# A change to a kernel

A Trainium2 kernel in raw Bass. Each change is traced through the code before it is run; then its result is given, and at the end why.

## The inputs

From the reference program:

~~~python
D_MODEL = 1024
BATCH = 1
SEQ = 512
DEPTH = 1
N_META = 16
DN_HEADS = 8
DN_HEAD_DIM = 128
DN_WIDTH = DN_HEADS * DN_HEAD_DIM
DN_CONV = 4
CHUNK = 64
SC_WIDTH = D_MODEL
SC_CONV = 3
D_FF = -(-8 * D_MODEL // (3 * 256)) * 256
EPS = 1e-6
PROJ_WIDTHS = (DN_WIDTH, DN_WIDTH, DN_WIDTH, DN_WIDTH, DN_HEADS, DN_HEADS,
               SC_WIDTH, SC_WIDTH, SC_WIDTH, D_MODEL, D_MODEL)
IN_WIDTH = sum(PROJ_WIDTHS)
kernel_name = "hybrid_gdn_shortconv_meta_block"
_drawn_inputs = setup_inputs
def setup_inputs(seed: int = 0) -> dict:
    key = jax.random.key(seed)
    ks = jax.random.split(key, 20)
    f32 = jnp.float32
    def nrm(k, shape, scale):
        return jax.random.normal(k, shape, f32) * scale
    def gain(k, shape):
        return 1.0 + 0.02 * jax.random.normal(k, shape, f32)
    dt = jnp.exp(jax.random.uniform(ks[5], (DEPTH, DN_HEADS), f32, np.log(1e-3), np.log(1e-1)))
    return {
        "x": nrm(ks[0], (BATCH, SEQ, D_MODEL), 1.0),
        "meta_tokens": nrm(ks[1], (N_META, D_MODEL), 1.0),
        "norm1": gain(ks[2], (DEPTH, D_MODEL)),
        "w_in": nrm(ks[3], (DEPTH, D_MODEL, IN_WIDTH), D_MODEL ** -0.5),
        "conv_qkv": nrm(ks[4], (DEPTH, DN_CONV, 3 * DN_WIDTH), DN_CONV ** -0.5),
        "a_log": jnp.log(jax.random.uniform(ks[6], (DEPTH, DN_HEADS), f32, 1.0, 16.0)),
        "dt_bias": dt + jnp.log(-jnp.expm1(-dt)),
        "o_norm": gain(ks[7], (DEPTH, DN_HEAD_DIM)),
        "w_dn_out": nrm(ks[8], (DEPTH, DN_WIDTH, D_MODEL), DN_WIDTH ** -0.5),
        "conv_sc": nrm(ks[9], (DEPTH, SC_CONV, SC_WIDTH), SC_CONV ** -0.5),
        "w_sc_out": nrm(ks[10], (DEPTH, SC_WIDTH, D_MODEL), SC_WIDTH ** -0.5),
        "w_o": nrm(ks[11], (DEPTH, D_MODEL, D_MODEL), D_MODEL ** -0.5),
        "norm2": gain(ks[12], (DEPTH, D_MODEL)),
        "w_gate_up": nrm(ks[13], (DEPTH, D_MODEL, 2 * D_FF), D_MODEL ** -0.5),
        "w_down": nrm(ks[14], (DEPTH, D_FF, D_MODEL), D_FF ** -0.5),
        "final_norm": gain(ks[15], (D_MODEL,)),
    }
def setup_inputs(seed=0):
    import zlib
    import numpy as np
    out = dict(_drawn_inputs(seed))
    spreads = {}
    factors = {'norm1': 2.668, 'o_norm': 28.74, 'norm2': 13.072, 'final_norm': 8.188}
    for name, (base, spread) in spreads.items():
        noise = np.random.default_rng([zlib.crc32(name.encode()), seed]).standard_normal(out[name].shape)
        drawn = base * np.exp(spread * noise) if base else spread * noise
        out[name] = __import__('jax').numpy.asarray(drawn.astype(out[name].dtype))
    for name, factor in factors.items():
        out[name] = (out[name] * factor).astype(out[name].dtype)
    return out
~~~

## The kernel

This version passes the check below. Parts that the changes do not touch are left out, as marked.

~~~python
from contextlib import ExitStack
import concourse.bass as bass
from concourse import mybir
D = 1024
T = 512
META = 16
L = META + T
HALF = L // 2
HEADS = 8
FF = 2816
KT = D // 128
FT = FF // 128
NJ = T // 128
EPS = 1e-6
LEVELS = [2, 4, 8, 16, 32, 64]
META_LEVELS = 3
BLOCKS = [(kind, h) for h in range(HEADS) for kind in ("q", "k", "v", "z", "c", "u", "b")]
BLOCKS += [(kind, m) for m in range(KT) for kind in ("gb", "sc")]
BLOCKS += [("ga", 0)] + [x for m in range(KT - 1) for x in (("ga", m + 1), ("dn", m))] + [("dn", KT - 1)]
BLOCKS += [("wo", m) for m in range(KT)]
BLOCKS += [(kind, m) for m in range(FT) for kind in ("gate", "up")]
MAIN = len(BLOCKS)
DOWN = FT * KT // 8
STREAM = MAIN + DOWN
AT = {b: n for n, b in enumerate(BLOCKS)}
WIDE = ("q", "k", "v", "c", "u")
CONV = ("q", "k", "v", "u")
STEPS = 28
PRE = 20
DELTA_FROM = 4
NORM1, NORM2, NORMF = 0, 8, 16
CQKV = 24
CSC = CQKV + 24 * 4
ONORM = CSC + 8 * 3
ALOG = ONORM + 1
DTB = ALOG + 8
NSMALL = DTB + 8
CI, CONE, CTRI, CREV, CLEV = 0, 1, 2, 3, 4
NCONST = CLEV + 1 + len(LEVELS)
GATES = [b for b in BLOCKS if b[0] in ("gb", "ga")]
DOWN_ENDS = {MAIN + (FT * m + FT - 1) // 8 + 1: m for m in range(KT)}
def conv_number(kind, h):
    return 4 * h + CONV.index(kind)
def gate_number(kind, m):
    return GATES.index((kind, m))
def hybrid_block_kernel(nc, h_t, w_stream, w_ba, small, consts, out):
    f32 = mybir.dt.float32
    f32r = mybir.dt.float32r
    ALU = mybir.AluOpType
    ACT = mybir.ActivationFunctionType
    ctx = ExitStack()
    with ctx:
        def sem(name):
            return ctx.enter_context(nc.semaphore(name))
        def sb(name, shape, dt=f32, where=ctx):
            return where.enter_context(nc.sbuf_tensor(name, shape, dt))
        bank = [ctx.enter_context(nc.psum_tensor(f"bank{i}", [128, 512], f32)) for i in range(8)]
        big = [bank[0:2], bank[2:4]]
        dbank = bank[4:8]
        cst = sb("cst", [128, NCONST, 128])
        ident, ones, tri, rev = (cst[:, c, :] for c in (CI, CONE, CTRI, CREV))
        sm = sb("sm", [128, NSMALL])
        w_raw = sb("w_raw", [128, 3, 1024])
        w_hi = sb("w_hi", [128, 2, 1024], f32r)
# ... lines 65 to 69 left out
        x_hi = sb("x_hi", [128, KT, L], f32r, mix_mem)
        x_lo = sb("x_lo", [128, KT, L], f32r, mix_mem)
        yb_hi = sb("yb_hi", [128, KT, T], f32r, mix_mem)
        yb_lo = sb("yb_lo", [128, KT, T], f32r, mix_mem)
        h_in = sb("h_in", [128, KT, L], f32, mix_mem)
        raw = sb("raw", [128, 2, 3 + L], f32, mix_mem)
        cv = sb("cv", [128, 2, L], f32, mix_mem)
# ... lines 77 to 80 left out
        qkv = sb("qkv", [128, 3, L], f32, mix_mem)
        zs = sb("zs", [128, 2, T], f32, mix_mem)
        tile4 = [128, NJ, 128]
        xt = sb("xt", [128, 2, NJ, 128], f32, mix_mem)
        xd = sb("xd", tile4, f32, mix_mem)
# ... lines 86 to 110 left out
        wba = sb("wba", [128, KT * 16], f32, mix_mem)
        wba_hi = sb("wba_hi", [128, KT, 16], f32r, mix_mem)
        wba_lo = sb("wba_lo", [128, KT, 16], f32r, mix_mem)
# ... lines 114 to 120 left out
        mkdec = sb("mkdec", [META, 128], f32, mix_mem)
        mvb = sb("mvb", [META, 128], f32, mix_mem)
        mvnew = wba[0:META, :]
        sq1, xnf = qkv, cv
        rs1 = cbuf
        mixb = h_in
        mix_mem.close()
        ffn_mem = ctx.enter_context(ExitStack())
        f_hi = sb("f_hi", [128, FT, T], f32r, ffn_mem)
# ... lines 130 to 139 left out
        const_in, small_in, ba_in = sem("const_in"), sem("small_in"), sem("ba_in")
# ... lines 141 to 144 left out
        xlo_even, q_squared, k_squared, km_sums, km_copied, k_sums, q_sums, mt_ready, u_updated, t_updated = (
            sem(n) for n in ("xlo_even", "q_squared", "k_squared", "km_sums", "km_copied", "k_sums", "q_sums", "mt_ready",
                             "u_updated", "t_updated"))
        rs1_ready, k_root, q_root, o_root = (sem(n) for n in ("rs1_ready", "k_root", "q_root", "o_root"))
# ... lines 149 to 151 left out
        block_done = sem("block_done")
        x_squared, x_sums, xn_ready, xhi_ready, xlo_ready = (
            sem(n) for n in ("x_squared", "x_sums", "xn_ready", "xhi_ready", "xlo_ready"))
        zeroed = sem("zeroed")
        wba_hi_ready, wba_ready, ba_done, eb_ready, az_ready, ln_ready, g_ready, cums_done, exps_ready, tokens_ready = (
            sem(n) for n in ("wba_hi_ready", "wba_ready", "ba_done", "eb_ready", "az_ready", "ln_ready", "g_ready",
                             "cums_done", "exps_ready", "tokens_ready"))
# ... lines 159 to 161 left out
        yb_ready, ybhi_ready, yblo_ready = sem("yb_ready"), sem("ybhi_ready"), sem("yblo_ready")
        qk_squared, v_turned, diag_ready, vb_ready, qk_sums, gc_spread = (
            sem(n) for n in ("qk_squared", "v_turned", "diag_ready", "vb_ready", "qk_sums", "gc_spread"))
        q_ready, k_ready, egc_ready, dif_ready, xd_ready = (
            sem(n) for n in ("q_ready", "k_ready", "egc_ready", "dif_ready", "xd_ready"))
# ... lines 167 to 186 left out
        def cols(ap, b, which):
            return ap.rearrange("p (g two b) -> p g two b", two=2, b=b)[:, :, which, :]
        def flat(t):
            return t[:, :, :].rearrange("p j c -> p (j c)")
        def per_chunk(t, h, first=0, n=NJ):
            return t[:, first:first + n, h].unsqueeze(2).broadcast_to([128, n, 128])
        def all_chunks(m):
            return m.unsqueeze(1).broadcast_to([128, NJ, 128])
        def wait_result_read(engine, kind, m):
            if kind in ("q", "k", "v"):
                engine.wait_ge(raw_ready, 3 * m + ("q", "k", "v").index(kind) + 1)
            elif kind in ("gb", "ga"):
                engine.wait_ge(ge_ready, gate_number(kind, m) + 1)
            else:
                engine.wait_ge({"z": zs_ready, "c": c_ready, "u": c_used, "b": yb_ready, "sc": mixb_ready, "dn": dn_gated,
                                "wo": h1_ready, "gate": tg_ready, "up": f_ready}[kind], m + 1)
        def wait_gate_used(engine, i):
            kind, m = GATES[i]
            engine.wait_ge({"gb": mixb_ready, "ga": dn_gated}[kind], m + 1)
        block = ctx.enter_context(nc.Block())
        @block.sync
        def _(sp):
            for part in range(4):
                sp.dma_start(h_in[:, 2 * part:2 * part + 2, :], h_t[:, 2 * part:2 * part + 2, :]).then_inc(h_loaded[part], 16)
            for n in range(STREAM):
                if n >= 3:
                    sp.wait_ge(wlo_ready, 2 * (n - 2))
                sp.dma_start(w_raw[:, n % 3, :], w_stream[n, :, :]).then_inc(w_in[n % 3], 16)
            for m in range(KT):
                sp.wait_ge(y_ready, m + 1)
                sp.dma_start(out[:, m, :], h1[:, m, :]).then_inc(stored, 16)
            sp.wait_ge(stored, 16 * KT)
        @block.gpsimd
        def _(pool):
            chain = [0]
            def link(ins):
                chain[0] += 1
                ins.then_inc(pool_chain, 1)
                pool.wait_ge(pool_chain, chain[0])
            def mult(to, a, b):
                return nc.gpsimd.tensor_tensor(to, a, b, ALU.mult)
            nc.gpsimd.memset(raw[:, :, 0:3], 0.0)
            nc.gpsimd.memset(eps[:, 0:1], EPS)
            nc.gpsimd.memset(eps[:, 1:2], 128 * EPS)
            nc.gpsimd.memset(mpb[:, :, :], 0.0).then_inc(zeroed, 1)
            def split_weights(n, half):
                at = slice(512 * half, 512 * half + 512)
                pool.wait_ge(whi_ready, 2 * n + half + 1)
                if n >= 2:
                    pool.wait_ge(block_done, n - 1)
                nc.gpsimd.tensor_tensor(w_lo[:, n % 2, at], w_raw[:, n % 3, at], w_hi[:, n % 2, at].bitcast(f32),
                                        ALU.subtract).then_inc(wlo_ready, 1)
            split_weights(0, 0)
            split_weights(0, 1)
            for k in range(1, KT, 2):
                pool.wait_ge(xhi_ready, k + 1)
                nc.gpsimd.tensor_tensor(x_lo[:, k, :], xnf[:, k % 2, 0:L], x_hi[:, k, :].bitcast(f32),
                                        ALU.subtract).then_inc(xlo_ready, 1)
            def delta_steps():
                for h in range(-1, HEADS):
                    for step in range(0 if h >= 0 else PRE, STEPS):
                        if step == 0:
                            pool.wait_ge(a_ready, h + 1)
                            mult(alev[:, 0, :, :], am[:, :, :], all_chunks(cst[:, CLEV + 1, :])).then_inc(alev_ready, 1)
                        if step == 1:
                            nc.gpsimd.memset(cols(flat(pb[:, 0, :, :]), LEVELS[0], 0), 0.0).then_inc(pb_cleared, 1)
                            pool.wait_ge(ma_ready, h + 1)
                            link(mult(mt[:, :], ma[:, :], cst[0:META, CLEV, 0:META]))
                            nc.gpsimd.tensor_tensor(mt[:, :], ident[0:META, 0:META], mt[:, :], ALU.subtract)
                            for l in range(META_LEVELS):
                                ins = mult(malev[:, l, :], ma[:, :], cst[0:META, CLEV + 1 + l, 0:META])
                            ins.then_inc(mt_ready, 1)
                        if step == 2:
                            mult(alev[:, 1, :, :], am[:, :, :], all_chunks(cst[:, CLEV + 2, :])).then_inc(alev_ready, 1)
                            nc.gpsimd.memset(cols(flat(pb[:, 1, :, :]), LEVELS[1], 0), 0.0).then_inc(pb_cleared, 1)
                        if step == 3:
                            pool.wait_ge(q_ready, h + 1)
                            pool.wait_ge(egc_ready, h + 1)
                            mult(flat(qdec), flat(eg), qkv[:, 0, META:L]).then_inc(qdec_ready, 1)
                        if 4 <= step <= 10 and step % 2 == 0:
                            l = (step - 4) // 2
                            pool.wait_ge(du_done, len(LEVELS) * h + l + 1)
                            nc.gpsimd.memset(cols(flat(pb[:, l % 2, :, :]), LEVELS[l + 2], 0), 0.0).then_inc(pb_cleared, 1)
                            mult(alev[:, l % 2, :, :], am[:, :, :], all_chunks(cst[:, CLEV + 3 + l, :])).then_inc(alev_ready, 1)
                        if step == 22 and h + 1 < HEADS:
                            pool.wait_ge(tokens_ready, 1)
                            if h >= 0:
                                pool.wait_ge(ds_done, (NJ - 1) * (h + 1))
                            nc.gpsimd.tensor_tensor(dg[:, :, :], all_chunks(ident), per_chunk(gc, h + 1, 1), ALU.mult)
                            nc.gpsimd.tensor_tensor(mdg[:, :], ident[0:META, 0:META],
                                                    gc[0:META, 0, h + 1:h + 2].broadcast_to([META, META]),
                                                    ALU.mult).then_inc(diag_ready, 1)
                        if step == 27 and h >= 0:
                            pool.wait_ge(oghi_ready, h + 1)
                            nc.gpsimd.tensor_tensor(og_lo[:, h, :], flat(xd), og_hi[:, h, :].bitcast(f32),
                                                    ALU.subtract).then_inc(oglo_ready, 1)
                        yield
# ... lines 284 to 316 left out
        def _(act):
            chain = [0]
            def link(ins):
                chain[0] += 1
                ins.then_inc(act_chain, 1)
                act.wait_ge(act_chain, chain[0])
            def copy(to, x):
                return nc.scalar.activation(to, x, ACT.Copy)
            def inverse_root(to, sums, scale, eps_column):
                link(nc.scalar.activation(to, sums, ACT.Ln, scale=scale, bias=eps[:, eps_column:eps_column + 1]))
                return nc.scalar.activation(to, to, ACT.Exp, scale=-0.5)
            nc.scalar.preload_act_table_set("natural_log_exp_and_others")
            act.dma_start(cst[:, :, :], consts[:, :, :]).then_inc(const_in, 16)
            act.dma_start(sm[:, :], small[:, :]).then_inc(small_in, 16)
            act.dma_start(wba[:, :], w_ba[:, :]).then_inc(ba_in, 16)
            for k in range(KT):
                act.wait_ge(h_loaded[k // 2], 16)
                if k >= 2:
                    act.wait_ge(x_sums, k - 1)
                nc.scalar.activation(sq1[:, k % 2, :], h_in[:, k, :], ACT.Square).then_inc(x_squared, 1)
            act.wait_ge(x_sums, KT)
            act.wait_ge(zeroed, 1)
# ... lines 339 to 341 left out
            def split_weights(n, half):
                at = slice(512 * half, 512 * half + 512)
                act.wait_ge(w_in[n % 3], 16 * (n // 3 + 1))
                if n >= 2:
                    act.wait_ge(block_done, n - 1)
                copy(w_hi[:, n % 2, at], w_raw[:, n % 3, at]).then_inc(whi_ready, 1)
            split_weights(0, 0)
            split_weights(0, 1)
            for k in range(KT):
                act.wait_ge(xn_ready, k + 1)
                copy(x_hi[:, k, :], xnf[:, k % 2, 0:L]).then_inc(xhi_ready, 1)
            act.wait_ge(ba_in, 16)
            copy(wba_hi[:, :, :].rearrange("p k c -> p (k c)"), wba[:, :]).then_inc(wba_hi_ready, 1)
            def token_factors():
                act.wait_ge(ba_done, 1)
                ba = dbank[0][:, 0:16 * (NJ + 1)].rearrange("p (j c) -> p j c", c=16)
                nc.scalar.activation(beta[:, :, :], ba[:, :, 0:HEADS], ACT.Exp, scale=-1.0).then_inc(eb_ready, 1)
                act.wait_ge(small_in, 16)
                nc.scalar.activation(nea[:, :], sm[:, ALOG:ALOG + HEADS], ACT.Exp).then_inc(eb_ready, 1)
                act.wait_ge(az_ready, 1)
                link(nc.scalar.activation(ga2[:, :, :], ga1[:, :, :], ACT.Abs))
                link(nc.scalar.activation(ga2[:, :, :], ga2[:, :, :], ACT.Exp, scale=-1.0))
                nc.scalar.activation(ga2[:, :, :], ga2[:, :, :], ACT.Ln, bias=1.0).then_inc(ln_ready, 1)
            def token_decays():
                act.wait_ge(cums_done, 1)
                cums = dbank[1]
                nc.scalar.activation(be[:, :, :], cums[:, 0:32].rearrange("p (j c) -> p j c", c=HEADS), ACT.Exp)
                nc.scalar.activation(erev[:, 1:, :], cums[:, 32:64].rearrange("p (j c) -> p j c", c=HEADS), ACT.Exp)
                nc.scalar.activation(etot[:, :, :], cums[:, 64:96].rearrange("p (j c) -> p j c", c=HEADS), ACT.Exp)
                nc.scalar.activation(gc[:, 1:, :], cums[:, 0:32].rearrange("p (j c) -> p j c", c=HEADS), ACT.Copy)
                nc.scalar.activation(gc[0:META, 0, :], cums[0:META, 96:104], ACT.Copy)
                nc.scalar.activation(erev[0:META, 0, :], cums[0:META, 104:112], ACT.Exp).then_inc(exps_ready, 1)
            def delta_steps():
                for h in range(-1, HEADS):
                    nxt = h + 1
                    for step in range(0 if h >= 0 else PRE, STEPS):
# ... lines 378 to 406 left out
                        if nxt < HEADS:
# ... lines 408 to 410 left out
                            if step == 21:
                                act.wait_ge(qkv_ready, 3 * nxt + 2)
                                nc.scalar.activation(sqm[:, :], qkv[:, 1, 0:META], ACT.Square)
                                nc.scalar.activation(flat(am), qkv[:, 1, META:L], ACT.Square).then_inc(k_squared, 1)
                            if step == 24:
                                act.wait_ge(k_sums, nxt + 1)
                                act.wait_ge(km_copied, nxt + 1)
                                inverse_root(sqm[:, :], sqm[:, :], 1.0, 0)
                                inverse_root(flat(am), dbank[2][:, :], 1.0, 0).then_inc(k_root, 1)
                                act.wait_ge(q_sums, nxt + 1)
                                inverse_root(flat(xd), dbank[0][:, :], 1.0, 0).then_inc(q_root, 1)
                                act.wait_ge(dif_ready, nxt + 1)
                                xtn = flat(xt[:, nxt % 2, :, :])
                                nc.scalar.activation(xtn, xtn, ACT.Exp, scale=-1.0).then_inc(xd_ready, 1)
                                nc.scalar.activation(flat(eg), dbank[1][:, :], ACT.Exp).then_inc(egc_ready, 1)
                        if h >= 0:
                            if step == 24:
                                act.wait_ge(o_done, h + 1)
                                nc.scalar.activation(flat(osq), dbank[3][:, :], ACT.Square).then_inc(o_squared, 1)
                            if step == 25:
                                act.wait_ge(o_sums, h + 1)
                                inverse_root(flat(osq), dbank[2][:, :], 1.0, 1).then_inc(o_root, 1)
                            if step == 27:
                                act.wait_ge(ogf_ready, h + 1)
# ... lines 435 to 486 left out
            def silu(kind, h):
                i = ("q", "k", "v").index(kind)
                c = conv_number(kind, h)
                act.wait_ge(conv_ready, c + 1)
                if h:
                    act.wait_ge(qdec_ready, h)
                    act.wait_ge(qk_done, h)
                nc.scalar.activation(qkv[:, i, :], cv[:, c % 2, :], ACT.Silu).then_inc(qkv_ready, 1)
            delta = delta_steps()
            for n in range(STREAM + 1):
                chores = evacuate(n - 1, *BLOCKS[n - 1]) if 1 <= n <= MAIN else iter(())
                for q in range(4):
                    if n >= DELTA_FROM:
                        next(delta, None)
                    next(chores, None)
                    if q in (1, 2) and n + 1 < STREAM:
                        split_weights(n + 1, q - 1)
                    if q == 3 and 2 <= n and n - 2 < MAIN and BLOCKS[n - 2][0] in ("q", "k", "v"):
                        silu(*BLOCKS[n - 2])
                if n == 1:
                    token_factors()
                if n == 2:
                    token_decays()
# ... lines 510 to 521 left out
        def _(dve):
            chain = [0]
            def link(ins):
                chain[0] += 1
                ins.then_inc(dve_chain, 1)
                dve.wait_ge(dve_chain, chain[0])
            def mult(to, a, b):
                return nc.vector.tensor_tensor(to, a, b, ALU.mult)
            dve.wait_ge(small_in, 16)
            link(nc.vector.tensor_scalar(on_scaled[:, :], sm[:, ONORM:ONORM + 1], float(128) ** 0.5, None, ALU.mult))
            dve.wait_ge(rs1_ready, 1)
            for k in range(KT):
                if k >= 2:
                    dve.wait_ge(xlo_ready if k % 2 else xlo_even, k // 2)
                nc.vector.scalar_tensor_tensor(xnf[:, k % 2, :], h_in[:, k, :], sm[:, NORM1 + k:NORM1 + k + 1], rs1[:, :],
                                               ALU.mult, ALU.mult).then_inc(xn_ready, 1)
                if k % 2 == 0:
                    dve.wait_ge(xhi_ready, k + 1)
                    nc.vector.tensor_tensor(x_lo[:, k, :], xnf[:, k % 2, 0:L], x_hi[:, k, :].bitcast(f32),
                                            ALU.subtract).then_inc(xlo_even, 1)
            dve.wait_ge(wba_hi_ready, 1)
            nc.vector.tensor_tensor(wba_lo[:, :, :].rearrange("p k c -> p (k c)"), wba[:, :],
                                    wba_hi[:, :, :].rearrange("p k c -> p (k c)").bitcast(f32), ALU.subtract).then_inc(wba_ready, 1)
            def token_factors():
                dve.wait_ge(ba_done, 1)
                dve.wait_ge(eb_ready, 1)
                ba = dbank[0][:, 0:16 * (NJ + 1)].rearrange("p (j c) -> p j c", c=16)
                dtb = sm[:, DTB:DTB + HEADS].unsqueeze(1).broadcast_to([128, NJ + 1, HEADS])
                nc.vector.tensor_tensor(ga1[:, :, :], ba[:, :, HEADS:16], dtb, ALU.add).then_inc(az_ready, 1)
                dve.wait_ge(eb_ready, 2)
                link(nc.vector.tensor_scalar(beta[:, :, :], beta[:, :, :], 1.0, None, ALU.add))
                link(nc.vector.reciprocal(beta[:, :, :], beta[:, :, :]))
                link(nc.vector.tensor_scalar(nea[:, :], nea[:, :], -1.0, None, ALU.mult))
                dve.wait_ge(ln_ready, 1)
                link(nc.vector.tensor_scalar(ga1[:, :, :], ga1[:, :, :], 0.0, None, ALU.max))
                link(nc.vector.tensor_tensor(ga1[:, :, :], ga1[:, :, :], ga2[:, :, :], ALU.add))
                mult(g[:, :, :], ga1[:, :, :], nea[:, :].unsqueeze(1).broadcast_to([128, NJ + 1, HEADS])).then_inc(g_ready, 1)
            def token_decays():
                dve.wait_ge(exps_ready, 1)
                mult(be[:, :, :], be[:, :, :], beta[:, 1:, :]).then_inc(tokens_ready, 1)
            def delta_steps():
                def chunks(t):
                    return t[:, :].rearrange("p (j c) -> p j c", c=128)
                mbank = dbank[2]
                for h in range(-1, HEADS):
                    nxt = h + 1
                    for step in range(0 if h >= 0 else PRE, STEPS):
# ... lines 569 to 618 left out
                                                           ALU.mult, ALU.add).then_inc(state_ready, 1)
                        if nxt < HEADS:
                            xtn = xt[:, nxt % 2, :, :]
                            if step == 24:
                                dve.wait_ge(gc_spread, nxt + 1)
                                link(nc.vector.tensor_tensor(xtn, chunks(dbank[1]), per_chunk(gc, nxt, 1), ALU.subtract))
                                nc.vector.scalar_tensor_tensor(flat(xtn), flat(xtn), -1.0, flat(xtn), ALU.mult,
                                                               ALU.max).then_inc(dif_ready, 1)
                                dve.wait_ge(k_root, nxt + 1)
                                mult(qkv[:, 1, 0:META], qkv[:, 1, 0:META], sqm[:, :])
                                mult(qkv[:, 1, META:L], qkv[:, 1, META:L], flat(am)).then_inc(k_ready, 1)
                                dve.wait_ge(q_root, nxt + 1)
                                nc.vector.scalar_tensor_tensor(qkv[:, 0, META:L], qkv[:, 0, META:L], float(128) ** -0.5, flat(xd),
                                                               ALU.mult, ALU.mult).then_inc(q_ready, 1)
                            if step == 25:
                                dve.wait_ge(xd_ready, nxt + 1)
                                dve.wait_ge(k_ready, nxt + 1)
                                mult(am[:, :, :], xtn, per_chunk(beta, nxt, 1)).then_inc(xb_ready, 1)
                                mult(xtn, xtn, all_chunks(tri)).then_inc(xt_ready, 1)
                            if step == 26:
                                dve.wait_ge(v_turned, nxt + 1)
                                mult(vb[:, :, :], chunks(dbank[0]), per_chunk(beta, nxt, 1)).then_inc(vb_ready, 1)
                        if step == 26 and h >= 0:
                            if nxt < HEADS:
                                dve.wait_ge(q_ready, nxt + 1)
                            dve.wait_ge(o_root, h + 1)
                            link(nc.vector.scalar_tensor_tensor(flat(xd), dbank[3][:, :], on_scaled[:, 0:1], flat(osq), ALU.mult,
# ... lines 646 to 724 left out
            for n in range(STREAM + 1):
# ... lines 726 to 728 left out
                        next(delta, None)
                    next(chores, None)
                next(chores, None)
                if n == 1:
                    token_factors()
                if n == 2:
                    token_decays()
# ... lines 736 to 747 left out
        def _(pe):
            def mm(o, w, x, start=True, stop=True):
                return nc.tensor.matmul(o, w, x, start=start, stop=stop)
            def products(outs, n, tile, x_h, x_l, first, last):
                wh = w_hi[:, n % 2, tile * 128:(tile + 1) * 128]
                wl = w_lo[:, n % 2, tile * 128:(tile + 1) * 128]
                for w, xs, a in ((wh, x_h, 0), (wh, x_l, 1), (wl, x_h, 2)):
                    for o, x in zip(outs, xs):
                        ins = mm(o, w, x, start=first and a == 0, stop=last and a == 2)
                return ins
            pe.wait_ge(const_in, 16)
            for k in range(KT):
                pe.wait_ge(x_squared, k + 1)
                for s in range(2):
                    ins = mm(big[0][s][:, 0:HALF], ones, sq1[:, k % 2, s * HALF:(s + 1) * HALF], start=k == 0, stop=k == KT - 1)
                ins.then_inc(x_sums, 1)
            def token_projections():
                pe.wait_ge(wba_ready, 1)
                for j in range(NJ + 1):
                    at = slice(0, 128) if j == 0 else slice(META + 128 * (j - 1), META + 128 * j)
                    o = dbank[0][:, 16 * j:16 * j + 16]
                    for k in range(KT):
                        mm(o, x_hi[:, k, at], wba_hi[:, k, :], start=k == 0, stop=False)
                        mm(o, x_hi[:, k, at], wba_lo[:, k, :], start=False, stop=False)
                        ins = mm(o, x_lo[:, k, at], wba_hi[:, k, :], start=False, stop=k == KT - 1)
                ins.then_inc(ba_done, 1)
            def token_sums():
                pe.wait_ge(g_ready, 1)
                gs = g[:, 1:, :].rearrange("p j h -> p (j h)")
                mm(dbank[1][:, 0:32], tri, gs)
                mm(dbank[1][:, 32:64], rev, gs)
                mm(dbank[1][:, 64:96], ones, gs)
                mm(dbank[1][0:META, 96:104], tri[0:META, 0:META], g[0:META, 0, :])
                mm(dbank[1][0:META, 104:112], rev[0:META, 0:META], g[0:META, 0, :]).then_inc(cums_done, 1)
            def delta_steps():
# ... lines 783 to 787 left out
                for h in range(-1, HEADS):
                    nxt = h + 1
                    for step in range(0 if h >= 0 else PRE, STEPS):
# ... lines 791 to 893 left out
                        if nxt < HEADS:
                            if step == 21:
                                if h < 0:
                                    pe.wait_ge(tokens_ready, 1)
                                pe.wait_ge(q_squared, nxt + 1)
                                mm(dbank[0][:, :], ones, flat(xd)).then_inc(q_sums, 1)
                            if step == 24:
                                pe.wait_ge(diag_ready, nxt + 1)
                                pe.wait_ge(km_copied, nxt + 1)
                                if h >= 0:
                                    pe.wait_ge(vn_ready, NJ * (h + 1))
                                mm(dbank[1][:, :], ones, flat(dg)).then_inc(gc_spread, 1)
                        if step == 25 and h >= 0:
                            pe.wait_ge(o_squared, h + 1)
                            if nxt < HEADS:
                                pe.wait_ge(k_root, nxt + 1)
                            mm(dbank[2][:, :], ones, flat(osq)).then_inc(o_sums, 1)
                        if step == 26 and nxt < HEADS:
                            pe.wait_ge(q_root, nxt + 1)
                            pe.wait_ge(qkv_ready, 3 * nxt + 3)
                            for j in range(NJ):
# ... lines 915 to 918 left out
            for n, (kind, m) in enumerate(BLOCKS):
                x_h, x_l = {"sc": (yb_hi, yb_lo), "dn": (og_hi, og_lo), "wo": (yb_hi, yb_lo), "gate": (og_hi, og_lo),
                            "up": (og_hi, og_lo)}.get(kind, (x_hi, x_lo))
                if n >= 2:
                    wait_result_read(pe, *BLOCKS[n - 2])
                if kind == "sc":
                    pe.wait_ge(yblo_ready, KT)
                if kind == "dn":
                    pe.wait_ge(oglo_ready, KT)
                if kind == "wo":
                    pe.wait_ge(yblo_ready, 2 * KT)
                if kind in WIDE:
                    parts = [slice(0, HALF), slice(HALF, L)]
                    outs = [big[n % 2][s][:, 0:HALF] for s in range(2)]
# ... lines 933 to 936 left out
                for k in range(KT):
                    if k % 4 == 0:
                        pe.wait_ge(wlo_ready, 2 * n + k // 4 + 1)
                    if n == 0:
                        pe.wait_ge(xlo_ready if k % 2 else xlo_even, k // 2 + 1)
                    if kind == "gate" and m == 0:
                        pe.wait_ge(hnlo_ready, k + 1)
                    ins = products(outs, n, k, [x_h[:, k, s] for s in parts], [x_l[:, k, s] for s in parts], k == 0, k == KT - 1)
                    if k == KT - 1:
                        ins.then_inc(block_done, 1)
                    if k % 2 and n >= DELTA_FROM:
                        next(delta, None)
                if n == 0:
                    token_projections()
                if n == 1:
                    token_sums()
                if kind == "gate" and m == 0:
                    pe.wait_ge(sqa_ready, KT)
                    mm(dbank[0][:, :], ones, sqa[:, :]).then_inc(h_sums, 1)
            for d in range(DOWN):
                n = MAIN + d
# ... lines 958 to 975 left out
def kernel(x, meta_tokens, norm1, w_in, conv_qkv, a_log, dt_bias, o_norm, w_dn_out, conv_sc, w_sc_out, w_o, norm2,
# ... lines 977 to 980 left out
    def tiles(w):
        w = np.asarray(w)
        return w.reshape(w.shape[0] // 128, 128, w.shape[1] // 128, 128).transpose(2, 1, 0, 3).reshape(
            w.shape[1] // 128, 128, w.shape[0])
    def vector(v):
        return np.asarray(v).reshape(-1, 128).T
# ... lines 987 to 990 left out
    mats = {k: tiles(win[:, start[k]:start[k] + D]) for k in names if k != "ba"}
    gu = np.asarray(w_gate_up[0])
    mats |= {"sc": tiles(w_sc_out[0]), "dn": tiles(w_dn_out[0]), "wo": tiles(w_o[0]),
             "gate": tiles(gu[:, :FF]), "up": tiles(gu[:, FF:])}
# ... lines 995 to 997 left out
    w_ba = win[:, start["ba"]:start["ba"] + 16].reshape(KT, 128, 16).transpose(1, 0, 2).reshape(128, KT * 16)
# ... lines 999 to 1001 left out
    small = np.concatenate([vector(norm1[0]), vector(norm2[0]), vector(final_norm), cq, cs, vector(o_norm[0]),
                            np.broadcast_to(np.asarray(a_log[0]), (128, HEADS)),
                            np.broadcast_to(np.asarray(dt_bias[0]), (128, HEADS))], axis=1)
    r = np.arange(128)
    row, col = r[:, None], r[None, :]
    consts = [row == col, (row == col) | True, row <= col, row > col]
    for b in [1] + LEVELS:
        consts.append((row // (2 * b) == col // (2 * b)) & (row // b % 2 == 1) & (col // b % 2 == 0))
    consts = np.stack(consts, axis=1).astype(np.float32)
# ... lines 1011 to 1013 left out
    args = [nc.dram_tensor(k, a.shape, mybir.dt.from_np(a.dtype), kind="ExternalInput").ap() for k, a in arrays.items()]
    out = nc.dram_tensor("out", (128, KT, T), mybir.dt.float32, kind="ExternalOutput").ap()
# ... lines 1016 to 1019 left out
~~~

## The check

Each version is built for the chip and then run in the instruction-level simulator with its race detector on. The run must end, and the outputs must be finite and agree with the reference within bounds. A version can fail by a data race, a semaphore race, a deadlock, NaN or inf, wrong values, a read of memory that it has not written, or a refusal by the build. The simulator fills memory that was never written with NaN and refuses most reads of bytes that still belong to an earlier tile.

## Change 1, to the kernel above

~~~diff
--- before.py
+++ after.py
@@ -35,8 +35,9 @@
 ALOG = ONORM + 1
 DTB = ALOG + 8
 NSMALL = DTB + 8
-CI, CONE, CTRI, CREV, CLEV = 0, 1, 2, 3, 4
+CI, CTRI, CREV, CLEV = 0, 1, 2, 3
 NCONST = CLEV + 1 + len(LEVELS)
+EXP_LN_FROM = [("c", h) for h in range(HEADS)] + [("wo", 0)]
 GATES = [b for b in BLOCKS if b[0] in ("gb", "ga")]
 DOWN_ENDS = {MAIN + (FT * m + FT - 1) // 8 + 1: m for m in range(KT)}
 def conv_number(kind, h):
@@ -58,7 +59,9 @@
         big = [bank[0:2], bank[2:4]]
         dbank = bank[4:8]
         cst = sb("cst", [128, NCONST, 128])
-        ident, ones, tri, rev = (cst[:, c, :] for c in (CI, CONE, CTRI, CREV))
+        ident, tri, rev = (cst[:, c, :] for c in (CI, CTRI, CREV))
+        ones_mem = sb("ones_mem", [128, 128])
+        ones = ones_mem[:, :]
         sm = sb("sm", [128, NSMALL])
         w_raw = sb("w_raw", [128, 3, 1024])
         w_hi = sb("w_hi", [128, 2, 1024], f32r)
@@ -121,8 +124,10 @@
         mkdec = sb("mkdec", [META, 128], f32, mix_mem)
         mvb = sb("mvb", [META, 128], f32, mix_mem)
         mvnew = wba[0:META, :]
-        sq1, xnf = qkv, cv
+        sq1 = qkv
+        xnf = [cv[:, 0, :], cv[:, 1, :], qkv[:, 0, :], qkv[:, 1, :]]
         rs1 = cbuf
+        bat = xt[0:16, :, :, :].rearrange("p a j c -> p (a j c)")[:, 0:L]
         mixb = h_in
         mix_mem.close()
         ffn_mem = ctx.enter_context(ExitStack())
@@ -152,7 +157,7 @@
         block_done = sem("block_done")
         x_squared, x_sums, xn_ready, xhi_ready, xlo_ready = (
             sem(n) for n in ("x_squared", "x_sums", "xn_ready", "xhi_ready", "xlo_ready"))
-        zeroed = sem("zeroed")
+        zeroed, ones_ready, bat_done, bat_copied = (sem(n) for n in ("zeroed", "ones_ready", "bat_done", "bat_copied"))
         wba_hi_ready, wba_ready, ba_done, eb_ready, az_ready, ln_ready, g_ready, cums_done, exps_ready, tokens_ready = (
             sem(n) for n in ("wba_hi_ready", "wba_ready", "ba_done", "eb_ready", "az_ready", "ln_ready", "g_ready",
                              "cums_done", "exps_ready", "tokens_ready"))
@@ -208,7 +213,11 @@
         def _(sp):
             for part in range(4):
                 sp.dma_start(h_in[:, 2 * part:2 * part + 2, :], h_t[:, 2 * part:2 * part + 2, :]).then_inc(h_loaded[part], 16)
+            sp.dma_start(sm[:, :], small[:, :]).then_inc(small_in, 16)
             for n in range(STREAM):
+                if n == 2:
+                    sp.dma_start(wba[:, :], w_ba[:, :]).then_inc(ba_in, 16)
+                    sp.dma_start(cst[:, :, :], consts[:, :, :]).then_inc(const_in, 16)
                 if n >= 3:
                     sp.wait_ge(wlo_ready, 2 * (n - 2))
                 sp.dma_start(w_raw[:, n % 3, :], w_stream[n, :, :]).then_inc(w_in[n % 3], 16)
@@ -225,6 +234,7 @@
                 pool.wait_ge(pool_chain, chain[0])
             def mult(to, a, b):
                 return nc.gpsimd.tensor_tensor(to, a, b, ALU.mult)
+            nc.gpsimd.memset(ones, 1.0).then_inc(ones_ready, 1)
             nc.gpsimd.memset(raw[:, :, 0:3], 0.0)
             nc.gpsimd.memset(eps[:, 0:1], EPS)
             nc.gpsimd.memset(eps[:, 1:2], 128 * EPS)
@@ -240,7 +250,7 @@
             split_weights(0, 1)
             for k in range(1, KT, 2):
                 pool.wait_ge(xhi_ready, k + 1)
-                nc.gpsimd.tensor_tensor(x_lo[:, k, :], xnf[:, k % 2, 0:L], x_hi[:, k, :].bitcast(f32),
+                nc.gpsimd.tensor_tensor(x_lo[:, k, :], xnf[k % 4], x_hi[:, k, :].bitcast(f32),
                                         ALU.subtract).then_inc(xlo_ready, 1)
             def delta_steps():
                 for h in range(-1, HEADS):
@@ -326,9 +336,6 @@
                 link(nc.scalar.activation(to, sums, ACT.Ln, scale=scale, bias=eps[:, eps_column:eps_column + 1]))
                 return nc.scalar.activation(to, to, ACT.Exp, scale=-0.5)
             nc.scalar.preload_act_table_set("natural_log_exp_and_others")
-            act.dma_start(cst[:, :, :], consts[:, :, :]).then_inc(const_in, 16)
-            act.dma_start(sm[:, :], small[:, :]).then_inc(small_in, 16)
-            act.dma_start(wba[:, :], w_ba[:, :]).then_inc(ba_in, 16)
             for k in range(KT):
                 act.wait_ge(h_loaded[k // 2], 16)
                 if k >= 2:
@@ -349,12 +356,12 @@
             split_weights(0, 1)
             for k in range(KT):
                 act.wait_ge(xn_ready, k + 1)
-                copy(x_hi[:, k, :], xnf[:, k % 2, 0:L]).then_inc(xhi_ready, 1)
+                copy(x_hi[:, k, :], xnf[k % 4]).then_inc(xhi_ready, 1)
             act.wait_ge(ba_in, 16)
             copy(wba_hi[:, :, :].rearrange("p k c -> p (k c)"), wba[:, :]).then_inc(wba_hi_ready, 1)
             def token_factors():
                 act.wait_ge(ba_done, 1)
-                ba = dbank[0][:, 0:16 * (NJ + 1)].rearrange("p (j c) -> p j c", c=16)
+                ba = dbank[2][:, 0:16 * (NJ + 1)].rearrange("p (j c) -> p j c", c=16)
                 nc.scalar.activation(beta[:, :, :], ba[:, :, 0:HEADS], ACT.Exp, scale=-1.0).then_inc(eb_ready, 1)
                 act.wait_ge(small_in, 16)
                 nc.scalar.activation(nea[:, :], sm[:, ALOG:ALOG + HEADS], ACT.Exp).then_inc(eb_ready, 1)
@@ -412,13 +419,15 @@
                                 act.wait_ge(qkv_ready, 3 * nxt + 2)
                                 nc.scalar.activation(sqm[:, :], qkv[:, 1, 0:META], ACT.Square)
                                 nc.scalar.activation(flat(am), qkv[:, 1, META:L], ACT.Square).then_inc(k_squared, 1)
-                            if step == 24:
+                            if step == 22:
+                                act.wait_ge(q_sums, nxt + 1)
+                                inverse_root(flat(xd), dbank[0][:, :], 1.0, 0).then_inc(q_root, 1)
+                            if step == 23:
                                 act.wait_ge(k_sums, nxt + 1)
                                 act.wait_ge(km_copied, nxt + 1)
                                 inverse_root(sqm[:, :], sqm[:, :], 1.0, 0)
                                 inverse_root(flat(am), dbank[2][:, :], 1.0, 0).then_inc(k_root, 1)
-                                act.wait_ge(q_sums, nxt + 1)
-                                inverse_root(flat(xd), dbank[0][:, :], 1.0, 0).then_inc(q_root, 1)
+                            if step == 25:
                                 act.wait_ge(dif_ready, nxt + 1)
                                 xtn = flat(xt[:, nxt % 2, :, :])
                                 nc.scalar.activation(xtn, xtn, ACT.Exp, scale=-1.0).then_inc(xd_ready, 1)
@@ -427,7 +436,7 @@
                             if step == 24:
                                 act.wait_ge(o_done, h + 1)
                                 nc.scalar.activation(flat(osq), dbank[3][:, :], ACT.Square).then_inc(o_squared, 1)
-                            if step == 25:
+                            if step == 26:
                                 act.wait_ge(o_sums, h + 1)
                                 inverse_root(flat(osq), dbank[2][:, :], 1.0, 1).then_inc(o_root, 1)
                             if step == 27:
@@ -501,8 +510,10 @@
                     next(chores, None)
                     if q in (1, 2) and n + 1 < STREAM:
                         split_weights(n + 1, q - 1)
-                    if q == 3 and 2 <= n and n - 2 < MAIN and BLOCKS[n - 2][0] in ("q", "k", "v"):
+                    if q == 0 and 2 <= n and n - 2 < MAIN and BLOCKS[n - 2][0] in ("q", "k", "v"):
                         silu(*BLOCKS[n - 2])
+                    if q == 0 and n < MAIN and BLOCKS[n] in EXP_LN_FROM:
+                        nc.scalar.preload_act_table_set("natural_log_exp_and_others")
                 if n == 1:
                     token_factors()
                 if n == 2:
@@ -530,14 +541,15 @@
             dve.wait_ge(small_in, 16)
             link(nc.vector.tensor_scalar(on_scaled[:, :], sm[:, ONORM:ONORM + 1], float(128) ** 0.5, None, ALU.mult))
             dve.wait_ge(rs1_ready, 1)
-            for k in range(KT):
-                if k >= 2:
-                    dve.wait_ge(xlo_ready if k % 2 else xlo_even, k // 2)
-                nc.vector.scalar_tensor_tensor(xnf[:, k % 2, :], h_in[:, k, :], sm[:, NORM1 + k:NORM1 + k + 1], rs1[:, :],
-                                               ALU.mult, ALU.mult).then_inc(xn_ready, 1)
-                if k % 2 == 0:
-                    dve.wait_ge(xhi_ready, k + 1)
-                    nc.vector.tensor_tensor(x_lo[:, k, :], xnf[:, k % 2, 0:L], x_hi[:, k, :].bitcast(f32),
+            for k in range(KT + 2):
+                if k < KT:
+                    if k >= 4:
+                        dve.wait_ge(xlo_ready if k % 2 else xlo_even, k // 2 - 1)
+                    nc.vector.scalar_tensor_tensor(xnf[k % 4], h_in[:, k, :], sm[:, NORM1 + k:NORM1 + k + 1], rs1[:, :],
+                                                   ALU.mult, ALU.mult).then_inc(xn_ready, 1)
+                if k >= 2 and k % 2 == 0:
+                    dve.wait_ge(xhi_ready, k - 1)
+                    nc.vector.tensor_tensor(x_lo[:, k - 2, :], xnf[(k - 2) % 4], x_hi[:, k - 2, :].bitcast(f32),
                                             ALU.subtract).then_inc(xlo_even, 1)
             dve.wait_ge(wba_hi_ready, 1)
             nc.vector.tensor_tensor(wba_lo[:, :, :].rearrange("p k c -> p (k c)"), wba[:, :],
@@ -545,7 +557,7 @@
             def token_factors():
                 dve.wait_ge(ba_done, 1)
                 dve.wait_ge(eb_ready, 1)
-                ba = dbank[0][:, 0:16 * (NJ + 1)].rearrange("p (j c) -> p j c", c=16)
+                ba = dbank[2][:, 0:16 * (NJ + 1)].rearrange("p (j c) -> p j c", c=16)
                 dtb = sm[:, DTB:DTB + HEADS].unsqueeze(1).broadcast_to([128, NJ + 1, HEADS])
                 nc.vector.tensor_tensor(ga1[:, :, :], ba[:, :, HEADS:16], dtb, ALU.add).then_inc(az_ready, 1)
                 dve.wait_ge(eb_ready, 2)
@@ -619,6 +631,10 @@
                                                            ALU.mult, ALU.add).then_inc(state_ready, 1)
                         if nxt < HEADS:
                             xtn = xt[:, nxt % 2, :, :]
+                            if step == 23:
+                                dve.wait_ge(q_root, nxt + 1)
+                                nc.vector.scalar_tensor_tensor(qkv[:, 0, META:L], qkv[:, 0, META:L], float(128) ** -0.5, flat(xd),
+                                                               ALU.mult, ALU.mult).then_inc(q_ready, 1)
                             if step == 24:
                                 dve.wait_ge(gc_spread, nxt + 1)
                                 link(nc.vector.tensor_tensor(xtn, chunks(dbank[1]), per_chunk(gc, nxt, 1), ALU.subtract))
@@ -627,9 +643,6 @@
                                 dve.wait_ge(k_root, nxt + 1)
                                 mult(qkv[:, 1, 0:META], qkv[:, 1, 0:META], sqm[:, :])
                                 mult(qkv[:, 1, META:L], qkv[:, 1, META:L], flat(am)).then_inc(k_ready, 1)
-                                dve.wait_ge(q_root, nxt + 1)
-                                nc.vector.scalar_tensor_tensor(qkv[:, 0, META:L], qkv[:, 0, META:L], float(128) ** -0.5, flat(xd),
-                                                               ALU.mult, ALU.mult).then_inc(q_ready, 1)
                             if step == 25:
                                 dve.wait_ge(xd_ready, nxt + 1)
                                 dve.wait_ge(k_ready, nxt + 1)
@@ -638,7 +651,7 @@
                             if step == 26:
                                 dve.wait_ge(v_turned, nxt + 1)
                                 mult(vb[:, :, :], chunks(dbank[0]), per_chunk(beta, nxt, 1)).then_inc(vb_ready, 1)
-                        if step == 26 and h >= 0:
+                        if step == 27 and h >= 0:
                             if nxt < HEADS:
                                 dve.wait_ge(q_ready, nxt + 1)
                             dve.wait_ge(o_root, h + 1)
@@ -729,6 +742,11 @@
                         next(delta, None)
                     next(chores, None)
                 next(chores, None)
+                if n == 0:
+                    dve.wait_ge(bat_done, 1)
+                    for s in range(2):
+                        ins = nc.vector.tensor_copy(bat[:, s * HALF:(s + 1) * HALF], dbank[s][0:16, 0:HALF])
+                    ins.then_inc(bat_copied, 1)
                 if n == 1:
                     token_factors()
                 if n == 2:
@@ -755,7 +773,7 @@
                     for o, x in zip(outs, xs):
                         ins = mm(o, w, x, start=first and a == 0, stop=last and a == 2)
                 return ins
-            pe.wait_ge(const_in, 16)
+            pe.wait_ge(ones_ready, 1)
             for k in range(KT):
                 pe.wait_ge(x_squared, k + 1)
                 for s in range(2):
@@ -763,13 +781,18 @@
                 ins.then_inc(x_sums, 1)
             def token_projections():
                 pe.wait_ge(wba_ready, 1)
+                for k in range(KT):
+                    for w, x, a in ((wba_hi, x_hi, 0), (wba_hi, x_lo, 1), (wba_lo, x_hi, 2)):
+                        for s in range(2):
+                            ins = mm(dbank[s][0:16, 0:HALF], w[:, k, :], x[:, k, s * HALF:(s + 1) * HALF],
+                                     start=k == 0 and a == 0, stop=k == KT - 1 and a == 2)
+                ins.then_inc(bat_done, 1)
+            def turn_token_projections():
+                pe.wait_ge(const_in, 16)
+                pe.wait_ge(bat_copied, 1)
                 for j in range(NJ + 1):
                     at = slice(0, 128) if j == 0 else slice(META + 128 * (j - 1), META + 128 * j)
-                    o = dbank[0][:, 16 * j:16 * j + 16]
-                    for k in range(KT):
-                        mm(o, x_hi[:, k, at], wba_hi[:, k, :], start=k == 0, stop=False)
-                        mm(o, x_hi[:, k, at], wba_lo[:, k, :], start=False, stop=False)
-                        ins = mm(o, x_lo[:, k, at], wba_hi[:, k, :], start=False, stop=k == KT - 1)
+                    ins = nc.tensor.transpose(dbank[2][:, 16 * j:16 * j + 16], bat[:, at], ident[0:16, 0:16])
                 ins.then_inc(ba_done, 1)
             def token_sums():
                 pe.wait_ge(g_ready, 1)
@@ -897,7 +920,7 @@
                                     pe.wait_ge(tokens_ready, 1)
                                 pe.wait_ge(q_squared, nxt + 1)
                                 mm(dbank[0][:, :], ones, flat(xd)).then_inc(q_sums, 1)
-                            if step == 24:
+                            if step == 23:
                                 pe.wait_ge(diag_ready, nxt + 1)
                                 pe.wait_ge(km_copied, nxt + 1)
                                 if h >= 0:
@@ -908,7 +931,7 @@
                             if nxt < HEADS:
                                 pe.wait_ge(k_root, nxt + 1)
                             mm(dbank[2][:, :], ones, flat(osq)).then_inc(o_sums, 1)
-                        if step == 26 and nxt < HEADS:
+                        if step == 24 and nxt < HEADS:
                             pe.wait_ge(q_root, nxt + 1)
                             pe.wait_ge(qkv_ready, 3 * nxt + 3)
                             for j in range(NJ):
@@ -921,12 +944,8 @@
                             "up": (og_hi, og_lo)}.get(kind, (x_hi, x_lo))
                 if n >= 2:
                     wait_result_read(pe, *BLOCKS[n - 2])
-                if kind == "sc":
-                    pe.wait_ge(yblo_ready, KT)
                 if kind == "dn":
                     pe.wait_ge(oglo_ready, KT)
-                if kind == "wo":
-                    pe.wait_ge(yblo_ready, 2 * KT)
                 if kind in WIDE:
                     parts = [slice(0, HALF), slice(HALF, L)]
                     outs = [big[n % 2][s][:, 0:HALF] for s in range(2)]
@@ -939,16 +958,20 @@
                         pe.wait_ge(wlo_ready, 2 * n + k // 4 + 1)
                     if n == 0:
                         pe.wait_ge(xlo_ready if k % 2 else xlo_even, k // 2 + 1)
+                    if kind in ("sc", "wo") and m == 0:
+                        pe.wait_ge(yblo_ready, (KT if kind == "wo" else 0) + k + 1)
                     if kind == "gate" and m == 0:
                         pe.wait_ge(hnlo_ready, k + 1)
                     ins = products(outs, n, k, [x_h[:, k, s] for s in parts], [x_l[:, k, s] for s in parts], k == 0, k == KT - 1)
                     if k == KT - 1:
                         ins.then_inc(block_done, 1)
+                    if n == 1 and k == 1:
+                        turn_token_projections()
                     if k % 2 and n >= DELTA_FROM:
                         next(delta, None)
                 if n == 0:
                     token_projections()
-                if n == 1:
+                if n == 2:
                     token_sums()
                 if kind == "gate" and m == 0:
                     pe.wait_ge(sqa_ready, KT)
@@ -1004,7 +1027,7 @@
                             np.broadcast_to(np.asarray(dt_bias[0]), (128, HEADS))], axis=1)
     r = np.arange(128)
     row, col = r[:, None], r[None, :]
-    consts = [row == col, (row == col) | True, row <= col, row > col]
+    consts = [row == col, row <= col, row > col]
     for b in [1] + LEVELS:
         consts.append((row // (2 * b) == col // (2 * b)) & (row // b % 2 == 1) & (col // b % 2 == 0))
     consts = np.stack(consts, axis=1).astype(np.float32)
~~~

### Trace

1. Hunks in order.
 - `CONE` goes; cst has one slab fewer and `EXP_LN_FROM` is new.
 - `ones` becomes `ones_mem`, [128,128].
 - `xnf` becomes four slots: cv 0/1 and qkv 0/1. `bat` is partitions 0:16 of `xt`.
 - New semaphores: `ones_ready`, `bat_done`, `bat_copied`.
 - sm, wba and cst DMAs move from the scalar queue to SP.
 - Pool sets `ones`, and `x_lo` uses `xnf[k % 4]`.
 - ACT: `ba` in dbank[2]; q root at step 22, k root at 23, exps at 25, o root at 26; silu at q == 0; table preloads.
 - DVE: four-slot norm loop, q scaling at 23, og at 27, `bat` copies at n == 0.
 - PE: `ones_ready`, transposed projections into dbank[0] and dbank[1], turned into dbank[2]; gc spread at 23, v turn at 24, per-k `yblo_ready`, token_sums after block 2.
 - Host consts drop the all-ones matrix.

2. Constants. `CI, CTRI, CREV, CLEV = 0, 1, 2, 3` matches the host list of three, then [1] + LEVELS = 7 slabs; NCONST = 3+1+6 = 10. cst loses 512 bytes per partition and `ones_mem` adds 512, so space is level. PE waits `ones_ready` 1 before its first `ones` matmul.

3. Is cst read before its DMA lands? PE used to wait `const_in` first of all; that wait now sits in `turn_token_projections`, inside block 1. Reads before it on PE are only `ones`. Pool's first printed read of ident, h = -1 step 22, waits `tokens_ready`; that follows `exps_ready`, `cums_done`, `g_ready`, `ba_done`, hence `const_in`. DVE's tri at step 25 follows `gc_spread`. PE's token_sums and delta run after its own wait. SP issues the DMA at n == 2, ahead of any wait in its loop, so it cannot be held.

4. sm and wba. DVE waits `small_in` 16 at its start and ACT before ALOG. ACT waits `ba_in` before `wba_hi`; DVE reads wba after `wba_hi_ready`. Each increment is still one 16 on its own semaphore.

5. Norm slots. Is a slot overwritten while still read?
 - k = 4 reuses slot 0 and waits `xlo_even` 1, posted at trip k = 2 by the x_lo[0] subtract, itself behind `xhi_ready` 1.
 - k = 5 waits `xlo_ready` 1, Pool's x_lo[1].
 - k = 6 waits `xlo_even` 2, posted at trip 4 for x_lo[2].
 - k = 7 waits `xlo_ready` 2, x_lo[3].
 - Trip 8 subtracts x_lo[6] after `xhi_ready` 7; trip 9 does nothing. `xlo_even` ends at 4, what PE's `k // 2 + 1` needs at k = 6.
 No wait refers to a later trip, so the loop drains.

6. Slots 2 and 3 overlay sq1, which is qkv. PE's reads of sq1 end at `x_sums` KT; ACT waits for that before rs1, and DVE waits `rs1_ready` before writing. At the other end silu first writes qkv[:,0] at n = 2, after `conv_ready` 1. Its input comes from block 0, whose products wait for every `xlo_even` and `xlo_ready`. The ACT copies of xnf post `xhi_ready`, which the x_lo subtracts wait for before they post `xlo_even` and `xlo_ready`. All old readers are ordered.

7. Token projections. After block 0, PE writes `dbank[s][0:16, 0:HALF]`: 264 fp32, 1056 bytes, one bank each, K = 128, stationary 16 columns, both operands f32r. start is set at k = 0, a = 0 and stop at k = 7, a = 2; each s has its own bank, so neither start clears the other's bits. DVE waits `bat_done` and copies two halves filling columns 0:528 of `bat`; xt gives 2*4*128 = 1024 columns. `bat_copied` rides the second copy; the Trainium skill's VectorE page says the next op starts only once the pipe is empty, so the first copy has finished.

8. Turning. PE does five transposes of [16,128] with ident [16,16] into 16-column ranges of dbank[2], columns 0:80, all 128 partitions. The j = 4 slice is 400:528, inside L. All are fp32, so output and input dtypes agree. Does this damage block 1's open accumulation? Block 1 is kind k, n % 2 = 1, so big[1], banks 2 and 3; dbank[2] is bank 6. The Trainium skill's PSUM page makes the zero region one bank, and clears bits, not data, so earlier transposes in bank 6 survive.

9. Readers of dbank[2]. ACT reads columns for beta after `ba_done`; DVE waits `eb_ready` 1 before its read, so the two do not meet in the bank. PE's later use of bank 6 follows token_sums, which waits `g_ready`, posted after both reads. token_sums' write to dbank[1] follows `bat_copied`. xt is next written by DVE at step 24, well after `ba_done`.

10. Startup cycle? PE's block 1 needs `wlo_ready` 3 before the turn; ACT splits block 1 at n = 0. DVE at n = 0 waits only `bat_done`, reached after block 0 and `wba_ready`, which DVE posted earlier. ACT splits block 2 at n = 1 before token_factors. PE's block 2 needs `wlo_ready` 5 and 6 and `raw_ready` 1, none behind `g_ready`. ACT's token_decays at the end of n = 2 waits `cums_done` after block 2, and split 3 has been made. No cycle.

11. Step moves, head h beside nxt. Chain for q: PE 21 `q_sums`, ACT 22 `q_root`, DVE 23 `q_ready`, PE 24 turns v into dbank[0] after `q_root`, DVE 26 reads after `v_turned`. The gc chain: Pool 22 `diag_ready`, PE 23 `gc_spread`, DVE 24 `dif_ready`, ACT 25 reads dbank[1], then `xd_ready` to DVE 25. DVE's read of dbank[1] is linked before `dif_ready`, so ACT does not collide. The o chain: ACT 24 `o_squared`, PE 25 `o_sums` after `k_root` (ACT 23), ACT 26 `o_root`, DVE 27, ACT 27 on `ogf_ready`. Every producer is at an earlier or equal step on its engine.

12. xd is shared by the q root and og. DVE's og at 27 waits `q_ready`, posted after DVE read xd at 23. am: ACT root at 23, DVE reads at 24 and overwrites at 25 after `k_ready`. Both hold.

13. Could silu at q == 0 deadlock? For v it runs at n = 7*nxt+4, after step 20 and before ACT 22, while DVE's step 23 waits `q_root` in its own trip of that n. If the v convolution were finished only after that step, ACT and DVE would wait on each other. DVE's convolve placement (lines 646 to 728) is left out, so this stays open and not a finding. The waits `qdec_ready` and `qk_done` travel with silu. Likewise `vn_ready` and `km_copied` at PE 23 have producers in omitted delta_steps lines.

14. `yblo_ready` per k: for sc, k+1, reaching KT at k = 7; for wo, KT+k+1, reaching 2*KT. Later blocks of each kind follow m = 0 on PE's in-order queue. The poster is in omitted evacuate lines; the count suits in-order posting. Preloads in ACT's queue touch no tensor.

15. Forecast: no fault follows from the printed lines. The riskiest new access is xnf in qkv, closed by `dve.wait_ge(xlo_ready if k % 2 else xlo_even, k // 2 - 1)` and by the sums before `rs1_ready`. The remaining doubt is a deadlock through the earlier silu or the earlier gc spread. A pass is expected.

Verdict before the run: it passes the check (chance of passing: 80 in 100).

### Result

The version passed the check.

## Why change 1 passed

A near version read memory that it had not written, or went out of bounds:

~~~text
RuntimeError: Attempt to read data for psum tensor bank4 (id: 5) accessed memory that's partially uninitialized
~~~

From that version to this one:

~~~diff
--- before.py
+++ after.py
@@ -362,5 +362,5 @@
             def token_factors():
                 act.wait_ge(ba_done, 1)
-                ba = dbank[0][:, 0:16 * (NJ + 1)].rearrange("p (j c) -> p j c", c=16)
+                ba = dbank[2][:, 0:16 * (NJ + 1)].rearrange("p (j c) -> p j c", c=16)
                 nc.scalar.activation(beta[:, :, :], ba[:, :, 0:HEADS], ACT.Exp, scale=-1.0).then_inc(eb_ready, 1)
                 act.wait_ge(small_in, 16)
@@ -558,5 +558,5 @@
                 dve.wait_ge(ba_done, 1)
                 dve.wait_ge(eb_ready, 1)
-                ba = dbank[0][:, 0:16 * (NJ + 1)].rearrange("p (j c) -> p j c", c=16)
+                ba = dbank[2][:, 0:16 * (NJ + 1)].rearrange("p (j c) -> p j c", c=16)
                 dtb = sm[:, DTB:DTB + HEADS].unsqueeze(1).broadcast_to([128, NJ + 1, HEADS])
                 nc.vector.tensor_tensor(ga1[:, :, :], ba[:, :, HEADS:16], dtb, ALU.add).then_inc(az_ready, 1)
~~~

The change moves the token projections between banks. `token_projections` now writes them transposed, `mm(dbank[s][0:16, 0:HALF], ...)`, so `dbank[0]` and `dbank[1]` hold results on 16 partitions only. `turn_token_projections` then puts the token-major form in `dbank[2][:, 16 * j:16 * j + 16]`, five ranges that fill columns 0:80 on all 128 partitions. Both readers must follow: `token_factors` on the scalar and on the vector engine take `ba = dbank[2][:, 0:16 * (NJ + 1)]`, exactly those 80 columns, after `ba_done`, which rides the last transpose.

The near version left both readers at `dbank[0]`. The message names `bank4`, and `dbank = bank[4:8]` makes that `dbank[0]`. A read of 128 partitions there meets 16 written ones: "partially uninitialized". The message names no instruction; the scalar engine's beta read is likely, since the vector engine's read waits `eb_ready` 1, which that read posts.

The deciding rule is in the code and the check: a reader must name the bank and partitions its producer wrote. In the kernel before the change `token_projections` wrote `dbank[0][:, 16 * j:16 * j + 16]` itself, so the same read lines were right there.

The trace in hindsight. The forecast was right. Steps 8 and 9 decide it: the transposes fill columns 0:80 of `dbank[2]` on 128 partitions, and the readers there wait `ba_done`. Step 7 already noted that `dbank[0]` gets partitions 0:16 only.

Step 7 has one false ground for a conclusion that stands, "the first copy has finished". The Vector page adds that a next op that is not held starts earlier, and it states that the DRAIN is not a data-visibility fence, so the pipeline flush does not prove the first copy's data visible when `bat_copied` rises. The simulator pass settles nothing about the chip there.

Step 11 reverses one order: at step 25 the scalar engine first posts `xd_ready` on the exp of `xtn`, and only then reads `dbank[1]` and posts `egc_ready`. The conclusion that the scalar engine does not collide with the vector engine's read stands, since both instructions follow `dif_ready`.

The doubts in step 13 about silu, `vn_ready` and `km_copied`, and in step 14 about the poster of `yblo_ready`, rested on left-out lines; the version passed the check, without deadlock, race or wrong values, which settles them for the simulator.

To carry over. When a change moves or transposes a PSUM result, check every reader's bank, partition range and columns against what the new producer writes, since the semaphore alone does not show that the reader names the right bank.
